# Filler matrix products on the tensor engine around the unit boundary of the recurrence phase

A Trainium2 kernel in raw Bass, reviewed for correctness before it was run.

## The reference

~~~python
import functools
import jax, jax.numpy as jnp
from jax import lax
import numpy as np
D_MODEL = 1024
BATCH = 1
SEQ = 1024
DEPTH = 1
DEC_BATCH = 8
DEC_SEQ = 4
PAST_LEN = 1024
PAGE_SIZE = 128
N_HEADS = 8
HEAD_DIM = 64
KV_HEADS = 4
ATT_WIDTH = N_HEADS * HEAD_DIM
IDX_HEADS = 8
IDX_DIM = 64
TOPK_MAX = 256
Q_BLOCK = 128
HG_HEADS = 4
HG_KDIM = 128
HG_VDIM = 128
HG_KWIDTH = HG_HEADS * HG_KDIM
HG_VWIDTH = HG_HEADS * HG_VDIM
HG_CHUNK = 64
D_FF = 2816
ROPE_THETA = 10000.0
NORM_EPS = 1e-6
_SEGMENTS = (ATT_WIDTH, KV_HEADS * HEAD_DIM, KV_HEADS * HEAD_DIM,
             IDX_HEADS * IDX_DIM, IDX_DIM, IDX_HEADS,
             HG_KWIDTH, HG_KWIDTH, HG_VWIDTH, HG_VWIDTH,
             D_MODEL, D_MODEL)
IN_COLS = sum(_SEGMENTS)
kernel_name = 'hybrid_dsa_hgrn2_macaron_step'
F32 = jnp.float32
def _split_cols(p):
    out, start = [], 0
    for width in _SEGMENTS:
        out.append(p[..., start:start + width])
        start += width
    return out
def _rms_norm(x, g):
    xf = x.astype(F32)
    y = xf * lax.rsqrt(jnp.mean(xf * xf, axis=-1, keepdims=True) + NORM_EPS)
    return (y * g.astype(F32)).astype(x.dtype)
def _rope(x, pos):
    d = x.shape[-1]
    half = d // 2
    inv = ROPE_THETA ** (-jnp.arange(half, dtype=F32) * 2.0 / d)
    ang = pos.astype(F32)[:, None] * inv[None, :]
    cos = jnp.cos(ang)[None, :, None, :]
    sin = jnp.sin(ang)[None, :, None, :]
    xf = x.astype(F32)
    x1, x2 = xf[..., :half], xf[..., half:]
    return jnp.concatenate([x1 * cos - x2 * sin, x2 * cos + x1 * sin], axis=-1).astype(x.dtype)
def _swiglu(x, w_gate, w_up, w_down):
    return (jax.nn.silu(x @ w_gate) * (x @ w_up)) @ w_down
def _idx_scores(qi, wi, ki):
    s = jnp.einsum('bthd,bsd->bths', qi.astype(F32), ki.astype(F32)) * (IDX_DIM ** -0.5)
    return jnp.einsum('bths,bth->bts', jax.nn.relu(s), wi.astype(F32))
def _gather_rows(rows, idx):
    return jax.vmap(lambda r, i: r[i])(rows, idx)
def _sparse_attend(q, ks, vs, valid):
    b, t, h, d = q.shape
    qg = q.reshape(b, t, KV_HEADS, h // KV_HEADS, d)
    logits = jnp.einsum('btgrd,btkgd->btgrk', qg, ks).astype(F32) * (d ** -0.5)
    logits = jnp.where(valid[:, :, None, None, :], logits, -jnp.inf)
    p = jax.nn.softmax(logits, axis=-1).astype(vs.dtype)
    o = jnp.einsum('btgrk,btkgd->btgrd', p, vs)
    return o.reshape(b, t, h * d).astype(q.dtype)
def _dsa_prompt(q, k, v, qi, ki, wi):
    b, t, h, d = q.shape
    topk = min(TOPK_MAX, t // 4)
    nb = t // Q_BLOCK
    key_pos = jnp.arange(t)
    def blocks(a):
        return a.reshape((b, nb, Q_BLOCK) + a.shape[2:]).swapaxes(0, 1)
    def one_block(args):
        qb, qib, wib, pb = args
        sc = _idx_scores(qib, wib, ki)
        sc = jnp.where(key_pos[None, None, :] <= pb[None, :, None], sc, -jnp.inf)
        _, sel = lax.top_k(sc, topk)
        valid = sel <= pb[None, :, None]
        return _sparse_attend(qb, _gather_rows(k, sel), _gather_rows(v, sel), valid)
    out = lax.map(one_block, (blocks(q), blocks(qi), blocks(wi), key_pos.reshape(nb, Q_BLOCK)))
    return out.swapaxes(0, 1).reshape(b, t, h * d)
def _dsa_sample(q, k, v, qi, ki, wi, *, layer, cache_k, cache_v, cache_ik, page_table):
    db, tn = q.shape[:2]
    n_pages = page_table.shape[1]
    ps = cache_k.shape[2]
    past = n_pages * ps
    total = past + tn
    topk = min(TOPK_MAX, total // 4)
    ki_past = cache_ik[layer, page_table].reshape(db, past, IDX_DIM)
    ki_all = jnp.concatenate([ki_past.astype(ki.dtype), ki], axis=1)
    qpos = past + jnp.arange(tn)
    sc = _idx_scores(qi, wi, ki_all)
    sc = jnp.where(jnp.arange(total)[None, None, :] <= qpos[None, :, None], sc, -jnp.inf)
    _, sel = lax.top_k(sc, topk)
    valid = sel <= qpos[None, :, None]
    from_past = (sel < past)[..., None, None]
    sp = jnp.minimum(sel, past - 1)
    phys = jax.vmap(lambda pt, i: pt[i])(page_table, sp // ps)
    slot = sp % ps
    ns = jnp.clip(sel - past, 0, tn - 1)
    ks = jnp.where(from_past, cache_k[layer, phys, slot].astype(k.dtype), _gather_rows(k, ns))
    vs = jnp.where(from_past, cache_v[layer, phys, slot].astype(v.dtype), _gather_rows(v, ns))
    return _sparse_attend(q, ks, vs, valid)
def _gla_recurrence(q, k, v, logf, s0):
    b, t, h, kd = q.shape
    vd = v.shape[-1]
    c = HG_CHUNK if t % HG_CHUNK == 0 else t
    n = t // c
    def to_chunks(a):
        return a.astype(F32).reshape(b, n, c, h, a.shape[-1]).transpose(1, 0, 3, 2, 4)
    causal = jnp.tril(jnp.ones((c, c), dtype=bool))
    def step(S, inp):
        qc, kc, vc, gc = inp
        G = jnp.cumsum(gc, axis=2)
        o_inter = jnp.einsum('bhtk,bhkv->bhtv', qc * jnp.exp(G), S)
        diff = G[:, :, :, None, :] - G[:, :, None, :, :]
        decay = jnp.exp(jnp.where(causal[:, :, None], diff, -jnp.inf))
        A = jnp.einsum('bhtsk,bhsk->bhts', qc[:, :, :, None, :] * decay, kc)
        o = o_inter + jnp.einsum('bhts,bhsv->bhtv', A, vc)
        G_last = G[:, :, -1:, :]
        S = jnp.exp(G_last[:, :, 0, :])[..., None] * S + jnp.einsum('bhsk,bhsv->bhkv', kc * jnp.exp(G_last - G), vc)
        return S, o
    S, o = lax.scan(step, s0.astype(F32), (to_chunks(q), to_chunks(k), to_chunks(v), to_chunks(logf)))
    o = o.transpose(1, 0, 3, 2, 4).reshape(b, t, h, vd)
    return o, S
def _hgrn2_branch(hq, hf, hi, hg, lb, s0, hg_norm):
    b, t, _ = hq.shape
    q = jax.nn.silu(hq.astype(F32)).reshape(b, t, HG_HEADS, HG_KDIM) * (HG_KDIM ** -0.5)
    z = hf.astype(F32).reshape(b, t, HG_HEADS, HG_KDIM)
    lbh = lb.reshape(HG_HEADS, HG_KDIM)
    f = lbh + (1.0 - lbh) * jax.nn.sigmoid(z)
    k = (1.0 - lbh) * jax.nn.sigmoid(-z)
    v = hi.astype(F32).reshape(b, t, HG_HEADS, HG_VDIM)
    o, S = _gla_recurrence(q, k, v, jnp.log(f), s0)
    o = _rms_norm(o, hg_norm) * jax.nn.silu(hg.astype(F32).reshape(b, t, HG_HEADS, HG_VDIM))
    return o.reshape(b, t, HG_VWIDTH).astype(hq.dtype), S
def _layer(x, pos, attend, s0, lb, ffn1_norm, ffn1_w_gate, ffn1_w_up, ffn1_w_down, mix_norm, w_in,
           q_norm, k_norm, hg_norm, w_branch_attn, w_branch_hgrn, w_out,
           ffn2_norm, ffn2_w_gate, ffn2_w_up, ffn2_w_down):
    b, t, _ = x.shape
    x = x + 0.5 * _swiglu(_rms_norm(x, ffn1_norm), ffn1_w_gate, ffn1_w_up, ffn1_w_down)
    h = _rms_norm(x, mix_norm)
    q, k, v, qi, ki, wi, hq, hf, hi, hg, ga, gr = _split_cols(h @ w_in)
    q = _rope(_rms_norm(q.reshape(b, t, N_HEADS, HEAD_DIM), q_norm), pos)
    k = _rope(_rms_norm(k.reshape(b, t, KV_HEADS, HEAD_DIM), k_norm), pos)
    v = v.reshape(b, t, KV_HEADS, HEAD_DIM)
    qi = _rope(qi.reshape(b, t, IDX_HEADS, IDX_DIM), pos)
    ki = _rope(ki.reshape(b, t, 1, IDX_DIM), pos)[:, :, 0]
    wi = wi * (IDX_HEADS ** -0.5)
    att = attend(q, k, v, qi, ki, wi)
    rec, S = _hgrn2_branch(hq, hf, hi, hg, lb, s0, hg_norm)
    merged = jax.nn.sigmoid(ga) * (att @ w_branch_attn) + jax.nn.sigmoid(gr) * (rec @ w_branch_hgrn)
    x = x + merged @ w_out
    x = x + 0.5 * _swiglu(_rms_norm(x, ffn2_norm), ffn2_w_gate, ffn2_w_up, ffn2_w_down)
    return x, k, v, ki, S
def setup_inputs(seed: int = 0) -> dict:
    key = jax.random.key(seed)
    ks = jax.random.split(key, 26)
    n_pages = PAST_LEN // PAGE_SIZE
    n_used = DEC_BATCH * n_pages
    n_pool = n_used + max(1, n_used // 4)
    def nrm(k, shape, scale):
        return jax.random.normal(k, shape, F32) * scale
    def gain(k, shape):
        return 1.0 + 0.02 * jax.random.normal(k, shape, F32)
    page_table = jax.random.permutation(ks[6], n_pool)[:n_used].reshape(DEC_BATCH, n_pages).astype(jnp.int32)
    return {
        'x_prompt': nrm(ks[0], (BATCH, SEQ, D_MODEL), 1.0),
        'x_sample': nrm(ks[1], (DEC_BATCH, DEC_SEQ, D_MODEL), 1.0),
        'cache_k': nrm(ks[2], (DEPTH, n_pool, PAGE_SIZE, KV_HEADS, HEAD_DIM), 1.0),
        'cache_v': nrm(ks[3], (DEPTH, n_pool, PAGE_SIZE, KV_HEADS, HEAD_DIM), 1.0),
        'cache_idx_k': nrm(ks[4], (DEPTH, n_pool, PAGE_SIZE, IDX_DIM), 1.0),
        'state_hgrn': nrm(ks[5], (DEPTH, DEC_BATCH, HG_HEADS, HG_KDIM, HG_VDIM), 0.5),
        'page_table': page_table,
        'hg_lower_bound': nrm(ks[7], (DEPTH + 1, HG_KWIDTH), 0.1),
        'ffn1_norm': gain(ks[8], (DEPTH, D_MODEL)),
        'ffn1_w_gate': nrm(ks[9], (DEPTH, D_MODEL, D_FF), D_MODEL ** -0.5),
        'ffn1_w_up': nrm(ks[10], (DEPTH, D_MODEL, D_FF), D_MODEL ** -0.5),
        'ffn1_w_down': nrm(ks[11], (DEPTH, D_FF, D_MODEL), D_FF ** -0.5),
        'mix_norm': gain(ks[12], (DEPTH, D_MODEL)),
        'w_in': nrm(ks[13], (DEPTH, D_MODEL, IN_COLS), D_MODEL ** -0.5),
        'q_norm': gain(ks[14], (DEPTH, HEAD_DIM)),
        'k_norm': gain(ks[15], (DEPTH, HEAD_DIM)),
        'hg_norm': gain(ks[16], (DEPTH, HG_VDIM)),
        'w_branch_attn': nrm(ks[17], (DEPTH, ATT_WIDTH, D_MODEL), ATT_WIDTH ** -0.5),
        'w_branch_hgrn': nrm(ks[18], (DEPTH, HG_VWIDTH, D_MODEL), HG_VWIDTH ** -0.5),
        'w_out': nrm(ks[19], (DEPTH, D_MODEL, D_MODEL), D_MODEL ** -0.5),
        'ffn2_norm': gain(ks[20], (DEPTH, D_MODEL)),
        'ffn2_w_gate': nrm(ks[21], (DEPTH, D_MODEL, D_FF), D_MODEL ** -0.5),
        'ffn2_w_up': nrm(ks[22], (DEPTH, D_MODEL, D_FF), D_MODEL ** -0.5),
        'ffn2_w_down': nrm(ks[23], (DEPTH, D_FF, D_MODEL), D_FF ** -0.5),
    }
def reference(x_prompt, x_sample, cache_k, cache_v, cache_idx_k, state_hgrn, page_table, hg_lower_bound,
              ffn1_norm, ffn1_w_gate, ffn1_w_up, ffn1_w_down, mix_norm, w_in, q_norm, k_norm, hg_norm,
              w_branch_attn, w_branch_hgrn, w_out, ffn2_norm, ffn2_w_gate, ffn2_w_up, ffn2_w_down):
    lower_bounds = jnp.cumsum(jax.nn.softmax(hg_lower_bound.astype(F32), axis=0), axis=0)
    b, t = x_prompt.shape[:2]
    db, tn = x_sample.shape[:2]
    past_len = page_table.shape[1] * cache_k.shape[2]
    pos_prompt = jnp.arange(t)
    pos_sample = past_len + jnp.arange(tn)
    s0_prompt = jnp.zeros((b, HG_HEADS, HG_KDIM, HG_VDIM), F32)
    xp, xs = x_prompt, x_sample
    kp_l, vp_l, ikp_l, sp_l, ks_l, vs_l, iks_l, ss_l = [], [], [], [], [], [], [], []
    for l in range(DEPTH):
        w = (ffn1_norm[l], ffn1_w_gate[l], ffn1_w_up[l], ffn1_w_down[l], mix_norm[l], w_in[l],
             q_norm[l], k_norm[l], hg_norm[l], w_branch_attn[l], w_branch_hgrn[l], w_out[l],
             ffn2_norm[l], ffn2_w_gate[l], ffn2_w_up[l], ffn2_w_down[l])
        xp, kp, vp, ikp, sp = _layer(xp, pos_prompt, _dsa_prompt, s0_prompt, lower_bounds[l], *w)
        attend_sample = functools.partial(_dsa_sample, layer=l, cache_k=cache_k, cache_v=cache_v,
                                          cache_ik=cache_idx_k, page_table=page_table)
        xs, ksm, vsm, iksm, ssm = _layer(xs, pos_sample, attend_sample, state_hgrn[l], lower_bounds[l], *w)
        kp_l.append(kp); vp_l.append(vp); ikp_l.append(ikp); sp_l.append(sp.astype(x_prompt.dtype))
        ks_l.append(ksm); vs_l.append(vsm); iks_l.append(iksm); ss_l.append(ssm.astype(state_hgrn.dtype))
    return (xp, xs,
            jnp.stack(kp_l), jnp.stack(vp_l), jnp.stack(ikp_l), jnp.stack(sp_l),
            jnp.stack(ks_l), jnp.stack(vs_l), jnp.stack(iks_l), jnp.stack(ss_l))
_drawn_inputs = setup_inputs
def setup_inputs(seed=0):
    import zlib
    import numpy as np
    out = dict(_drawn_inputs(seed))
    spreads = {}
    factors = {'ffn1_norm': 5.712,
     'mix_norm': 2.728,
     'q_norm': 195.067,
     'k_norm': 27.711,
     'hg_norm': 26.901,
     'ffn2_norm': 29.979,
     'cache_k': 3.312,
     'cache_v': 3.433,
     'cache_idx_k': 3.528}
    for name, (base, spread) in spreads.items():
        noise = np.random.default_rng([zlib.crc32(name.encode()), seed]).standard_normal(out[name].shape)
        drawn = base * np.exp(spread * noise) if base else spread * noise
        out[name] = __import__('jax').numpy.asarray(drawn.astype(out[name].dtype))
    for name, factor in factors.items():
        out[name] = (out[name] * factor).astype(out[name].dtype)
    return out
~~~

## The kernel before

This version passed the check below.

Parts that the change does not touch are left out, as marked.

~~~python
import math
from contextlib import ExitStack
import numpy as np
import concourse.bass as bass
from concourse import mybir
from concourse.bass import DynSlice
F32 = mybir.dt.float32
F32R = mybir.dt.float32r
I32 = mybir.dt.int32
ACT = mybir.ActivationFunctionType
ALU = mybir.AluOpType
AX = mybir.AxisListType
P = 128
D = 1024
KD = D // P
SEQ = 1024
TILES = SEQ // P
TT = TILES + 1
DB, DT = 8, 4
NS = DB * DT
T = SEQ + NS
CH = 352
NCH = T // CH
TP = 1152
CHW = 384
CHUNK = [(0, 384), (384, 384), (768, 288)]
FF = 2816
NFF = FF // P
PAIRS = NFF // 2
EPS = 1e-6
UNIT = 1024
class Scope:
# ... lines 33 to 39 left out
    def __exit__(self, *a):
        self.blocks.close()
        for sem in self.cleared:
            self.nc.release_semaphore(sem)
# ... lines 44 to 46 left out
    def sb(self, name, shape, dt=F32, side=None, align=32):
        return self.stack.enter_context(self.nc.sbuf_tensor(f"{self.tag}_{name}", shape, dt, side=side, align_bytes=align))
    def ps(self, name, shape, dt=F32):
        return self.stack.enter_context(self.nc.psum_tensor(f"{self.tag}_{name}", shape, dt))
    def sem(self, name):
        self.sems.append(self.nc.alloc_semaphore(name=f"{self.tag}_{name}"))
# ... lines 53 to 59 left out
def split_product(nc, out, w_hi, w_lo, x_hi, x_lo, first, last):
    nc.tensor.matmul(out, w_hi, x_hi, start=first, stop=False)
    nc.tensor.matmul(out, w_hi, x_lo, start=False, stop=False)
    return nc.tensor.matmul(out, w_lo, x_hi, start=False, stop=last)
def idle_products(nc, out, ident, count):
    for _ in range(count):
        nc.tensor.matmul(out, ident[:, :], ident[:, :], start=True, stop=True)
RAW = 3
QS = 2 * NCH
OUTS_PER = NCH * KD
LOGS = "natural_log_exp_and_others"
# ... lines 71 to 84 left out
def feed_forward(nc, tag, xT, hhi, hlo, gain, w_gate, w_up, w_down, ident, ones, x_in=None, gain_row=None, next_gain=None,
                 y_out=None, constants=None, x_out=None, given=None, hand=None):
    HALF = KD // 2
    LAST = PAIRS - 1
    E0 = NCH if x_in is not None else 0
    S0 = NCH if x_in is not None else 1
    with Scope(nc, tag) as s:
# ... lines 92 to 586 left out
        def _(pe):
# ... lines 588 to 683 left out
            else:
                for e in range(S0, NCH):
                    sums(e)
                idle_products(nc, gu[:, 1, 1, 0:P], ident, 16)
                for q in range(3):
                    gate_up(0, q)
# ... lines 690 to 726 left out
HD = 64
HEADS, KV = 8, 4
CW = 256
SROW = P - NS
CHUNKS = [("v", 768, 0), ("q", 0, 0), ("hv", 2632, 0), ("q", 256, 2), ("hv", 2888, CW), ("k", 512, 0), ("qi", 1024, 0),
          ("qk", 1280, 2)]
LEAD = 3
PLAIN = [(c, n) for c in (0, 2, 4) for n in range(TT)]
NORMED = [(c, n) for c in (1, 3, 5) for n in range(TT)]
STEPS = PLAIN[:LEAD] + [step for j in range(3 * TT - LEAD) for step in (NORMED[j], PLAIN[j + LEAD])]
STEPS += [step for n in range(LEAD) for step in (NORMED[3 * TT - LEAD + n], (6, n))]
STEPS += [(6, n) for n in range(LEAD, TT)] + [(7, n) for n in range(TT)]
LOAD_AT = {1: 2, 5: 3, 12: 4, 16: 5, 25: 6, 40: 7}
SPLIT_AT = {0: 1, 6: 2, 10: 3, 17: 4, 22: 5, 35: 6, 57: 7}
WS = 4
KI_COLS = HD + HEADS
QK = CW + KI_COLS
# ... lines 744 to 756 left out
def token_projections(nc, hhi, hlo, w_in, q_gain, k_gain, cos, sin, ident, qT_d, kT_d, qiT_d, kiT_d, wi_d, hv_d,
                      k_prompt, k_sample, v_prompt, v_sample, ki_prompt, ki_sample, table, page_table, idx_pages, idx_pages_in,
                      cache_idx_k, hand):
    NC = len(CHUNKS)
    M = NC * TT
    KEEP_LATER = 4
    with Scope(nc, "tok") as s:
# ... lines 764 to 782 left out
        proj = s.ps("proj", [P, 4, 512])
        turned = s.ps("turned", [P, 2, 4, P])
        w_loaded = [s.sem(f"w_loaded{n}") for n in range(2)]
        tables_in, table_in = s.sem("tables_in"), s.sem("table_in")
# ... lines 787 to 897 left out
        def _(pe):
            def turn(m):
# ... lines 900 to 905 left out
                for b in range(2):
                    last = nc.tensor.transpose(turned[:, x % 2, b, :], out[:, m % 4, b * P:(b + 1) * P], ident[:, :])
                if kind(m) == "qk":
                    last = nc.tensor.transpose(turned[:, x % 2, 2, :], ki_out[:, STEPS[m][1] % 2, 0:2 * HD], ident[:, :])
                last.then_inc(turn_done, 1)
            idle_products(nc, proj[:, 3, 0:P], ident, 6)
            for m in range(M):
                c, n = STEPS[m]
# ... lines 914 to 932 left out
        def _(act):
# ... lines 934 to 943 left out
            def keep(m):
# ... lines 945 to 954 left out
                to, cols = (slice(n * P, (n + 1) * P), slice(0, P)) if n < TILES else (slice(SEQ, T), slice(SROW, P))
                last = nc.scalar.activation(stage[:, at % 2, :, to], turned[:, x, 0:2, cols], ACT.Copy)
                if kind(m) == "qk":
                    last = nc.scalar.activation(stage[:, 1 - at % 2, 0, to], turned[:, x, 2, cols], ACT.Copy)
                last.then_inc(kept_done, 1)
            act.wait_ge(hand.first_in, 16)
# ... lines 961 to 1053 left out
SLABS = TILES - 2 + 1
TOPK = 256
PAGES = 8
PS = 128
PAST = PAGES * PS
SW = PAST + DT
PADB = P + DT
FLOOR = -3.0e38
MASKED = -1.0e30
N_POOL = 80
SLOTS = 4
# ... lines 1065 to 1078 left out
def index_scores(nc, scores, qiT_d, kiT_d, wi_d, pages, pages_in, same_token, new_floor, ident, first, weights):
    with Scope(nc, "idx") as s:
# ... lines 1081 to 1097 left out
        big = s.ps("big", [P, 6 * 512])
        turned = s.ps("turned", [P, 2, 512])
        q_in = [s.sem(f"q_in{n}") for n in range(2)]
        q_hi_done, q_lo_done = s.sem("q_hi_done"), s.sem("q_lo_done")
# ... lines 1102 to 1161 left out
        def _(pe):
            def turn(b):
# ... lines 1164 to 1167 left out
                for x in range(2):
                    for g in range(4):
                        for half in range(2):
                            last = nc.tensor.matmul(turned[half * HD:(half + 1) * HD, x, g * PS:(g + 1) * PS],
                                                    pages[:, PAGES * b + 4 * x + g, :], ident[:, :], start=True, stop=True)
                    last.then_inc(page_turned, 1)
# ... lines 1174 to 1181 left out
            turn(0)
            idle_products(nc, big[:, 0:P], ident, 12)
            turn(1)
            idle_products(nc, big[:, 0:P], ident, 8)
            pe.wait_ge(wide_lo_done, 1)
            for b in range(DB):
# ... lines 1188 to 1201 left out
                last.then_inc(seq_scored, 1)
            idle_products(nc, turned[:, 0, 0:P], ident, 16)
            pe.wait_ge(sel_in, 16)
            pe.wait_ge(sample_part, 2)
# ... lines 1206 to 1210 left out
            for a, (t, h) in enumerate(steps):
# ... lines 1212 to 1224 left out
                last.then_inc(head_scored, 1)
            idle_products(nc, turned[:, 0, 0:P], ident, 28)
        def split_hi(t):
            nc.scalar.wait_ge(q_in[t % 2], 64 * (t // 2))
# ... lines 1229 to 1232 left out
        def _(act):
            for b in range(DB):
                for x in range(2):
                    cols = slice(x * 512, (x + 1) * 512)
                    act.wait_ge(page_turned, 2 * b + x + 1)
                    if b >= 2:
                        act.wait_ge(seq_scored, b - 1)
                    nc.scalar.activation(past_hi[:, b % 2, cols], turned[:, x, :], ACT.Copy).then_inc(past_hi_done, 1)
                if b == 0:
                    act.wait_ge(spread_done, 1)
# ... lines 1243 to 1269 left out
        def _(dve):
# ... lines 1271 to 1275 left out
            for b in range(DB):
                for x in range(2):
                    cols = slice(x * 512, (x + 1) * 512)
                    dve.wait_ge(past_hi_done, 2 * b + x + 1)
                    nc.vector.tensor_tensor(past_lo[:, b % 2, cols], turned[:, x, :], past_hi[:, b % 2, cols],
                                            ALU.subtract).then_inc(past_lo_done, 1)
                if b == 0:
# ... lines 1283 to 1308 left out
SECTIONS = [("silu", 1608, 2, 0), ("silu", 3144, 2, 4), ("forget", 2120, 2, 8), ("gate", 3656, 8, 16)]
FEATS = 32
# ... lines 1311 to 1460 left out
def attention(nc, mixed_d, masks, pages, first_pages_in, table, qT_d, kT_d, v_prompt, v_sample, cache_k, cache_v, causal, own,
              ident, values_in):
    SP_PAGES = 5
    PAGE_SHARES = 4
    LAST_SHARE = 16
    with Scope(nc, "att") as s:
# ... lines 1467 to 1493 left out
        big = s.ps("big", [P, 6 * 512])
        turned = s.ps("turned", [P, 2, 512])
        names = ("q_new", "k_new", "k0", "k1", "v", "v_new", "causal", "own")
        loaded = {n: s.sem(f"{n}_in") for n in names}
# ... lines 1498 to 1515 left out
        PAIR = HEADS // 2
# ... lines 1517 to 1524 left out
        SCALE = HD ** -0.5
# ... lines 1526 to 1624 left out
        def _(pe):
            def turn(b):
# ... lines 1627 to 1630 left out
                for f in range(4):
# ... lines 1632 to 1634 left out
                    for g in range(4):
                        last = nc.tensor.transpose(turned[:, x, g * PS:(g + 1) * PS],
                                                   pages[:, PAGES * (b % SLOTS) + 4 * x + g, f // 2 * P:(f // 2 + 1) * P], ident[:, :])
                    last.then_inc(page_turned, 1)
# ... lines 1639 to 1658 left out
            def score(a):
# ... lines 1660 to 1672 left out
                last.then_inc(scored, 1)
            idle_products(nc, turned[:, 0, 0:P], ident, 22)
            pe.wait_ge(s_logits, 2)
            score(0)
            score(1)
            for f in range(4):
# ... lines 1679 to 1681 left out
                for g in range(4):
                    last = nc.tensor.transpose(turned[:, x, g * P:(g + 1) * P],
                                               probs[:, G, (4 * x + g) * PS:(4 * x + g + 1) * PS], ident[:, :])
                last.then_inc(page_turned, 1)
# ... lines 1686 to 1718 left out
            def turn_probs(a):
# ... lines 1720 to 1724 left out
                for j in range(m):
                    last = nc.tensor.transpose(turned[:, 0, j * P:(j + 1) * P], probs[:, room(a), j * P:(j + 1) * P], ident[:, :])
                last.then_inc(low_turned, 1)
                if t:
                    if a:
                        pe.wait_ge(high_ready, high_before(a))
                    for j in range(m, t + 1):
                        last = nc.tensor.transpose(turned[:, 1, (j - m) * P:(j - m + 1) * P],
                                                   probs[:, room(a), j * P:(j + 1) * P], ident[:, :])
                    last.then_inc(high_turned, 1)
# ... lines 1735 to 1748 left out
            def mix_tiles(a, tiles):
                t = tile(steps[a][0])
                n = a % HEADS // 2
                G = n // 2
# ... lines 1753 to 1782 left out
        def _(act):
            act.wait_ge(spread_done, 1)
            for b in range(DB):
                for G in range(2):
                    act.wait_ge(page_turned, 4 * b + 2 * G + 2)
                    if b >= 2:
                        act.wait_ge(seq_scored, b - 1)
                    nc.scalar.activation(past[:, b % 2, G, 512:1024], turned[:, 1, :], ACT.Copy).then_inc(high_kept, 1)
                if b + SLOTS < DB:
                    load_pages(act, cache_k, b + SLOTS, pages_in, range(SP_PAGES, PAGES))
# ... lines 1793 to 1809 left out
            for G in range(2):
                act.wait_ge(page_turned, 4 * DB + 2 * G + 2)
                nc.scalar.activation(s_probsT[:, G, 4:8, :].rearrange("p a b -> p (a b)"), turned[:, 1, :], ACT.Copy
                                     ).then_inc(high_kept, 1)
            act.wait_ge(s_new, 2)
            for a in range(len(steps) + 6):
# ... lines 1816 to 1824 left out
                if 2 <= a <= len(steps) + 1 and tile(steps[a - 2][0]) >= 1:
# ... lines 1826 to 1830 left out
                    nc.scalar.activation(probsT[:, (a - 2) % 4, m:t + 1, :],
                                         turned[:, 1, 0:(t + 1 - m) * P].rearrange("p (a b) -> p a b", b=P), ACT.Copy
                                         ).then_inc(high_ready, 1)
                if a == LAST_SHARE + 1:
# ... lines 1835 to 1840 left out
        def _(dve):
# ... lines 1842 to 1846 left out
            for b in range(DB):
                for G in range(2):
                    dve.wait_ge(page_turned, 4 * b + 2 * G + 1)
                    if b >= 2:
                        dve.wait_ge(seq_scored, b - 1)
                    nc.vector.tensor_copy(past[:, b % 2, G, 0:512], turned[:, 0, :]).then_inc(low_kept, 1)
            dve.wait_ge(seq_scored, DB)
            for G in range(2):
# ... lines 1855 to 1881 left out
            for G in range(2):
                dve.wait_ge(page_turned, 4 * DB + 2 * G + 1)
                nc.vector.tensor_copy(s_probsT[:, G, 0:4, :].rearrange("p a b -> p (a b)"), turned[:, 0, :]
                                      ).then_inc(low_kept, 1)
            dve.wait_ge(new_turned, 1)
            nc.vector.tensor_copy(new_probsT[:, :, :].rearrange("p a b -> p (a b)"), out_ps[0:NS, 0:2 * P]
                                  ).then_inc(new_kept, 1)
            for a in range(len(steps) + 6):
# ... lines 1890 to 1897 left out
                if 2 <= a <= len(steps) + 1:
# ... lines 1899 to 1902 left out
                    nc.vector.tensor_copy(probsT[:, (a - 2) % 4, 0:n, :],
                                          turned[:, 0, 0:n * P].rearrange("p (a b) -> p a b", b=P)).then_inc(low_ready, 1)
                if a - 1 in out_steps:
                    i = out_steps.index(a - 1)
# ... lines 1907 to 1910 left out
HG = 4
LEVELS = [64, 32, 16, 8, 4, 2, 1]
NL = len(LEVELS) + 1
LATE = NL - 2
UW = SEQ // 2 + NS
def recurrence(nc, mixed_d, feat_d, hv_d, state_in, state_prompt, state_sample, bound, hg_gain, resets, level_masks,
               ident, ones, xT, x_d, x_in, w_raw, load_first):
    RING = 4
    HALF_AT = (0, 4 * HD)
    with Scope(nc, "hg") as s:
        f = s.sb("f", [P, T])
        G = s.sb("G", [P, T])
# ... lines 1923 to 1938 left out
        S = s.sb("S", [P, 2, P])
# ... lines 1940 to 1957 left out
        o_ps = s.ps("o_ps", [P, 512])
        turned = s.ps("turned", [P, 512])
        kd_ps, st_ps = turned[:, 0:P], turned[:, P:2 * P]
        sum_ps = s.ps("sum_ps", [P, 2, 512])
        tmp = sq
# ... lines 1963 to 1985 left out
        UNITS = 2 * HG
        CHUNKS_OF = (range(0, TILES // 2), range(TILES // 2, TT))
        COLS = (slice(0, SEQ // 2), slice(SEQ // 2, T))
        WIDTH = (SEQ // 2, T - SEQ // 2)
# ... lines 1990 to 1992 left out
        HALVES = 2 * TILES + 1
# ... lines 1994 to 2036 left out
        LAST = 2 * HG - 1
        ENDS = ((slice(SEQ // 2, SEQ), slice(0, SEQ // 2)), (slice(SEQ, T), slice(SEQ // 2, WIDTH[1])))
# ... lines 2039 to 2124 left out
        def _(pool):
# ... lines 2126 to 2136 left out
            def gated(h, u):
                V = 2 * h + u
# ... lines 2139 to 2160 left out
        def _(act):
# ... lines 2162 to 2165 left out
            def logs(h, u):
                U = 2 * h + u
# ... lines 2168 to 2176 left out
            def total_decay(h, u):
                U = 2 * h + u
# ... lines 2179 to 2184 left out
            def decays(h, u, passes):
                U = 2 * h + u
# ... lines 2187 to 2286 left out
        def _(dve):
# ... lines 2288 to 2306 left out
            def scan(h, u):
                U = 2 * h + u
# ... lines 2309 to 2315 left out
            def distances(h, u, passes):
                U = 2 * h + u
# ... lines 2318 to 2341 left out
            def carried_queries(h, u):
                U = 2 * h + u
# ... lines 2344 to 2348 left out
            def queries(h, u, passes):
                U = 2 * h + u
# ... lines 2351 to 2430 left out
                dve.wait_ge(tail_step, 4 * x + 2)
                nc.vector.tensor_scalar(tmp[:, at], tmp[:, at], -0.5, 1.5, ALU.mult, ALU.add).then_inc(tail_step, 1)
                dve.wait_ge(tail_step, 4 * x + 4)
                nc.vector.tensor_tensor(rec[:, cols], rec[:, cols], tmp[:, at], ALU.mult).then_inc(rec_ready, 1)
            def factor(h, u):
                V, w = 2 * h + u, WIDTH[u]
                dve.wait_ge(multiplied, 2 * V + 2)
                nc.vector.tensor_scalar(tmp[:, 0:w], tmp[:, 0:w], -0.5, 1.5, ALU.mult, ALU.add).then_inc(factor_ready, 1)
            def norm(h, u):
                V, w = 2 * h + u, WIDTH[u]
                dve.wait_ge(root_ready, V + 1)
                wait(dve, rec_stored[u], 16 * h)
                dve.wait_ge(gain_ready, 1)
                nc.vector.scalar_tensor_tensor(rec[:, COLS[u]], oT[:, COLS[u]], gain[:, 1:2], root[:, 0:w], ALU.mult,
                                               ALU.mult).then_inc(normed, 1)
            def unit(h, u, after, before, beyond):
                for j, (n, nxt) in enumerate(following(h, u, after)):
                    if n < TILES:
                        state(h, n)
                    else:
                        if not after:
                            end_variance(0)
                        new_states(h)
                    last = n == CHUNKS_OF[u][-1]
                    if after and j == 0:
                        distances(*after, (0, 2, 3))
                    if before and j == 1:
                        variance(*before)
                    if after and j == 1:
                        distances(*after, (5,))
                    if after and j == 2:
                        queries(*after, (2, 3, 4))
                    if before and j == 3:
                        factor(*before)
                    if u == 1 and j == 3:
                        decayed_states(h)
                    if beyond and last:
                        forget(*beyond)
                    if after and j == 3:
                        queries(*after, (6,))
                    if nxt and not last:
                        mask(*nxt)
                    if after and j == 0:
                        distances(*after, (4,))
                    if after and j == 1:
                        distances(*after, (6,))
                        carried_queries(*after)
                    if after and j == 2:
                        queries(*after, (5, 7))
                    if after and j == 3:
                        queries(*after, (1,))
                    if before and j == 3:
                        norm(*before)
                    if nxt and last:
                        mask(*nxt)
                    if beyond and last:
                        scan(*beyond)
            forget(0, 0)
            scan(0, 0)
            distances(0, 0, (0, *range(2, LATE + 1)))
            carried_queries(0, 0)
            queries(0, 0, (*range(2, LATE + 1), LATE + 1, 1))
            forget(0, 1)
            mask(0, 0)
            dve.wait_ge(gain_in, 16)
            nc.vector.tensor_scalar(gain[:, 1:2], gain[:, 0:1], float(P) ** -0.5, None, ALU.mult).then_inc(gain_ready, 1)
            scan(0, 1)
            heads_one_by_one(unit)
            end_norm(0)
            end_variance(1)
            end_norm(1)
        @block.tensor
        def _(pe):
            def pair_products(h, n):
                w = P if n < TILES else NS
                for i, x in halves_of(n):
                    if i < RING:
                        wait(pe, masked, masked_through(h - 1, HALVES - 1))
                    else:
                        pe.wait_ge(masked, masked_through(h, i - RING))
                    for y, lo, c in products_of(n, x):
                        moving = qL[:, y - 1, n * HD:n * HD + c] if y < NL else q[:, tile(n)]
                        last = nc.tensor.matmul(pairs[0:w, i % RING, lo:lo + c], kL[:, min(y - 1, LATE), tile(n)], moving,
                                                start=True, stop=True)
                    last.then_inc(pairs_done, 1)
            def turn(h, n):
                w = P if n < TILES else NS
                wait(pe, kdT_ready, TT * h + n)
                wait(pe, S_ready, TILES * h + n)
                nc.tensor.transpose(kd_ps[0:w, :], kd[:, tile(n)], ident[:, :]).then_inc(kd_turned, 1)
            def states(h, n):
                for u in range(2):
                    if n == CHUNKS_OF[u][0]:
                        pe.wait_ge(hv_loaded[u], 16 * (u + 1) * (h + 1))
                pe.wait_ge(kdT_ready, TT * h + n + 1)
                if n < TILES:
                    wait(pe, S_ready, TILES * h + n)
                    nc.tensor.matmul(st_ps, kdT[:, n % 2, :], hv[:, n, :], start=True, stop=True
                                     ).then_inc(st_done, 1)
                else:
                    pe.wait_ge(var_ready, 2 * h + 1)
                    pe.wait_ge(own_in, 16 * DB)
                    for x in range(2):
                        last = nc.tensor.matmul(sum_ps[:, x, :], kdT[:, n % 2, :],
                                                own_v[:, h, 4 * x:4 * x + 4, :].rearrange("p a b -> p (a b)"),
                                                start=True, stop=True)
                    last.then_inc(new_done, 1)
            def outputs(h, n, nxt):
                w = P if n < TILES else NS
                o, kept = o_ps[:, 0:w], attn[:, n % 2 if n < TILES else 2, :]
                wait(pe, o_kept, TT * h + n)
                carried = 0 < n < TILES
                if carried:
                    pe.wait_ge(S_ready, TILES * h + n)
                    nc.tensor.matmul(o, S[:, (n + 1) % 2, :], q_in[:, tile(n)], start=True, stop=False)
                order = halves_of(n) if carried else halves_of(n)[::-1]
                for i, x in order:
                    if nxt and (i, x) == order[-1]:
                        turn(*nxt)
                    pe.wait_ge(masked, masked_through(h, i))
                    for y, lo, c in products_of(n, x)[::1 if carried else -1]:
                        part = kept[:, HALF_AT[x] + lo:HALF_AT[x] + lo + c]
                        if y == NL:
                            last = nc.tensor.matmul(o, hv[:, n, :], part, start=not carried, stop=carried)
                        else:
                            last = nc.tensor.matmul(half(o, y, 1), hv[:, n, :], blocks(part, y), start=False, stop=(n == 0 and y == 1))
                if n == TILES:
                    pe.wait_ge(st_loaded, 16 * h + 16)
                    for b in range(DB):
                        if b % 2 == 0:
                            idle_products(nc, pairs[:, 3, 0:P], ident, 3)
                        last = nc.tensor.matmul(o[:, DT * b:DT * (b + 1)], st[:, b, :],
                                                q_in[:, SEQ + DT * b:SEQ + DT * (b + 1)], start=False, stop=(b == DB - 1))
                last.then_inc(o_done, 1)
            def sums(h, u):
                V, w = 2 * h + u, WIDTH[u]
                pe.wait_ge(squared, V + 1)
                wait(pe, var_ready, V)
                if u == 1:
                    pe.wait_ge(new_ready, h + 1)
                for x in range(u + 1):
                    c = w // (u + 1)
                    last = nc.tensor.matmul(sum_ps[:, x, 0:c], ones[:, :], sq[:, x * c:(x + 1) * c], start=True, stop=True)
                last.then_inc(summed, 1)
            def end_sums(x):
                at = ENDS[x][1]
                pe.wait_ge(squared, LAST + x + 1)
                nc.tensor.matmul(pairs[:, 1 + x, 0:at.stop - at.start], ones[:, :], sq[:, at], start=True, stop=True
                                 ).then_inc(summed, 1)
            def ready(h, u):
                if h == u == 0:
                    pe.wait_ge(zeroed, 1)
                pe.wait_ge(qL_ready, (NL - 1) * (2 * h + u + 1))
            def unit(h, u, after, before, beyond):
                for n, nxt in following(h, u, after):
                    last = n == CHUNKS_OF[u][-1]
                    if nxt and not last:
                        pair_products(*nxt)
                    outputs(h, n, None if last else nxt)
                    if nxt and last:
                        ready(*after)
                        pair_products(*nxt)
                        turn(*nxt)
                    if nxt:
                        states(*nxt)
                    if not after and n >= TILES - 1:
                        end_sums(n - TILES + 1)
                    if before and n == CHUNKS_OF[u][0]:
                        sums(*before)
                    elif n == 0:
                        for x in range(2):
                            nc.tensor.matmul(sum_ps[:, x, :], ident[:, :], kL[:, LATE, COLS[0]], start=True, stop=True)
            idle_products(nc, sum_ps[:, 0, 0:P], ident, 48)
            for n in range(1, NL - 1):
                pe.wait_ge(qL_ready, n)
                idle_products(nc, sum_ps[:, 0, 0:P], ident, 3)
            ready(0, 0)
            turn(0, 0)
            pair_products(0, 0)
            states(0, 0)
            heads_one_by_one(unit)
            idle_products(nc, turned[:, 0:P], ident, 24)
def load_branch_weights(engine, w_attn, w_hgrn, raw, w_loaded, n, u):
    wa = w_attn.rearrange("(G g r d) n -> g d G r n", G=2, g=2, r=2)
    wr = w_hgrn.rearrange("(k p) n -> p k n", p=P)
    halves = raw[:, u, :].rearrange("p (m k f) -> p m k f", m=2, k=4)
    for g in range(2):
        for G in range(2):
            engine.dma_start(halves[g * HD:(g + 1) * HD, 0, 2 * G:2 * G + 2, :], wa[g][:, G, :, DynSlice(n * P, P)]
                             ).then_inc(w_loaded[u], 16)
    engine.dma_start(halves[:, 1, :, :], wr[:, :, DynSlice(n * P, P)]).then_inc(w_loaded[u], 16)
def merge(nc, xT, x_in, mixed_d, feat_d, w_attn, w_hgrn, w_out, raw, w_loaded, ident, ones, end, w_gate, w_up, end_gain):
    RING = 3
    with Scope(nc, "merge") as s:
        bhi = end.branches[:, 0:8 * T].rearrange("p (a b) -> p a b", b=T)
        blo = end.branches[:, 8 * T:16 * T].rearrange("p (a b) -> p a b", b=T)
        square_sums = end.square_sums
        mhi = s.sb("mhi", [P, KD, T], F32R)
        mlo = s.sb("mlo", [P, KD, T], F32R)
        whi = s.sb("whi", [P, 2, UNIT], F32R)
        wlo = s.sb("wlo", [P, 2, UNIT], F32R)
        branch = s.sb("branch", [P, RING, 2, CH])
        gates_room = s.sb("gates", [P, 3, CH])
        both = square_sums[:, 0:2 * CH].rearrange("p (a b) -> p a b", a=2)
        gates = [[gates_room[:, 0, :], gates_room[:, 1, :]], [gates_room[:, 2, :], square_sums[:, 2 * CH:3 * CH]]]
        SQUARES = 2 * RING
        squares = branch[:, :, :, :].rearrange("p a b c -> p (a b) c")
        end_raw = gates_room[:, :, :].rearrange("p a b -> p (a b)")[:, 0:UNIT]
        var = square_sums[:, 0:CHW]
        free = branch[:, :, :, :].rearrange("p a b c -> p (a b c)")
        root, tmp = free[:, 0:CHW], free[:, 2 * CH:2 * CH + CHW]
        ps = s.ps("ps", [P, 2, 2, 512])
        out_ps = s.ps("out_ps", [P, 4, 512])
        branch_in = [s.sem(f"branch_in{n}") for n in range(RING)]
        gates_in = [s.sem(f"gates_in{n}") for n in range(2)]
        b_hi_done, b_lo_done = s.sem("b_hi_done"), s.sem("b_lo_done")
        w_hi_done, w_lo_done = s.sem("w_hi_done"), s.sem("w_lo_done")
        mult_done = s.sem("mult_done")
        ps_done, gated, summed, m_hi_done, m_lo_done = (s.sem("ps_done"), s.sem("gated"), s.sem("summed"),
                                                        s.sem("m_hi_done"), s.sem("m_lo_done"))
        out_done, out_added = s.sem("out_done"), s.sem("out_added")
        squared, gathered, last_gathered = s.sem("squared"), s.sem("gathered"), s.sem("last_gathered")
        var_summed, var_ready, logged, rooted, refined = (s.sem("var_summed"), s.sem("var_ready"), s.sem("logged"),
                                                          s.sem("rooted"), s.sem("refined"))
        block = s.block()
        parts = [(c, j) for c in range(NCH) for j in range(4)]
        def part_of(x, c, j):
            return x[:, 2 * j:2 * j + 2, c * CH:(c + 1) * CH]
        wo = w_out.rearrange("(k p) n -> p k n", p=P)
        def pairs(engine, body):
            body(0, 0, 0, True)
            with engine.Fori(1, 4) as i:
                body(0, i, i, False)
            with engine.Fori(0, 4) as i:
                body(1, i, i + 4, False)
        @block.sync
        def _(sp):
            def load_part(n):
                c, j = parts[n]
                if n >= RING:
                    sp.wait_ge(b_lo_done, n - RING + 1)
                sp.dma_start(branch[:, n % RING, :, :], part_of(mixed_d.rearrange("b p t -> p b t"), c, j)
                             ).then_inc(branch_in[n % RING], 16)
            def load_gates(i, y, first=False):
                u, c = y // 3, y % 3
                if not first:
                    sp.wait_ge(gated, 12 * i + 2 * y - 2)
                for m in range(2):
                    sp.dma_start(gates[y % 2][m],
                                 feat_d[DynSlice(16 + 8 * m + 2 * i + u, 1)][:, :, c * CH:(c + 1) * CH
                                                                             ].rearrange("a p t -> (a p) t")
                                 ).then_inc(gates_in[y % 2], 16)
            for n in range(8):
                load_part(n)
            load_gates(0, 0, True)
            load_gates(0, 1, True)
            for n in range(8, 12):
                load_part(n)
            for y in range(2, 6):
                load_gates(0, y)
            with sp.Fori(1, 4) as i:
                for y in range(6):
                    load_gates(i, y)
            sp.wait_ge(ps_done, 24)
            sp.wait_ge(gated, 48)
            sp.dma_start(end.gain[:, :], end_gain).then_inc(end.gain_in, 16)
            for u in range(4):
                if u:
                    sp.wait_ge(end.w_lo_done, u)
                sp.dma_start(end_raw.rearrange("p (k f) -> p k f", k=KD), gate_or_up(w_gate, w_up, 0, u)).then_inc(end.loaded, 16)
        @block.gpsimd
        def _(pool):
            s.clear_retired(pool)
            def body(kind, i, pair, first):
                for u in range(2):
                    if first:
                        continue
                    pool.wait_ge(w_lo_done, 2 * pair + u - 1)
                    if kind == 0:
                        load_branch_weights(pool, w_attn, w_hgrn, raw, w_loaded, 2 * i + u, u)
                    else:
                        pool.dma_start(raw[:, u, :].rearrange("p (k f) -> p k f", k=KD), wo[:, :, (2 * i + u) * P:(2 * i + u + 1) * P]
                                       ).then_inc(w_loaded[u], 16)
                        if 2 * i + u >= 5:
                            gather(2 * i + u - 4)
            def gather(m):
                for c in range(NCH):
                    n = NCH * (m - 1) + c
                    acc = square_sums[:, c * CH:(c + 1) * CH]
                    pool.wait_ge(squared, n + NCH + 1)
                    if n >= NCH:
                        pool.wait_ge(gathered, n - NCH + 1)
                    nc.gpsimd.tensor_tensor(acc, acc, squares[:, n % SQUARES, :], ALU.add).then_inc(gathered, 1)
            body(0, 0, 0, True)
            with pool.Fori(1, 4) as i:
                body(0, i, i, False)
            for i in range(4):
                body(1, i, i + 4, False)
            gather(4)
            gather(5)
        @block.scalar
        def _(act):
            def hi(u):
                nc.scalar.activation(whi[:, u, :], raw[:, u, :], ACT.Copy).then_inc(w_hi_done, 1)
            def square(m):
                for c in range(NCH):
                    n = NCH * (m - 1) + c
                    act.wait_ge(out_added, n + NCH + 1)
                    if n >= SQUARES:
                        act.wait_ge(gathered, n - SQUARES + 1)
                    dst = squares[:, n % SQUARES, :] if m else square_sums[:, c * CH:(c + 1) * CH]
                    nc.scalar.activation(dst, xT[:, m, c * CH:(c + 1) * CH], ACT.Square).then_inc(squared, 1)
            def last_square(n):
                act.wait_ge(out_added, 18 + n + 1)
                act.wait_ge(gathered, 15)
                nc.scalar.activation(squares[:, n, :], xT[:, KD - 2 + n % 2, n // 2 * CH:(n // 2 + 1) * CH], ACT.Square
                                     ).then_inc(squared, 1)
            def end_hi(u):
                act.wait_ge(end.loaded, 16 * u + 16)
                nc.scalar.activation(end.whi[:, u, :], end_raw, ACT.Copy).then_inc(end.w_hi_done, 1)
            for n, (c, j) in enumerate(parts):
                act.wait_ge(branch_in[n % RING], 16 * (n // RING) + 16)
                nc.scalar.activation(part_of(bhi, c, j), branch[:, n % RING, :, :], ACT.Copy).then_inc(b_hi_done, 1)
                if n in (0, 5):
# ... lines 2755 to 2879 left out
        def _(pe):
            def body(kind, i, pair, first):
                for u in range(2):
                    pe.wait_ge(w_lo_done, 2 * pair + u + 1)
                    for c in range(NCH):
# ... lines 2885 to 2897 left out
                        else:
# ... lines 2899 to 2906 left out
                            last.then_inc(out_done, 1)
            idle_products(nc, out_ps[:, 3, 0:P], ident, 14)
            body(0, 0, 0, True)
            with pe.Fori(1, 4) as i:
# ... lines 2911 to 2927 left out
OUTS = [("y_prompt", (1, SEQ, D)), ("y_sample", (DB, DT, D)), ("k_prompt", (1, 1, SEQ, KV, HD)), ("v_prompt", (1, 1, SEQ, KV, HD)),
        ("idx_k_prompt", (1, 1, SEQ, HD)), ("hgrn_prompt", (1, 1, HG, P, P)), ("k_sample", (1, DB, DT, KV, HD)),
        ("v_sample", (1, DB, DT, KV, HD)), ("idx_k_sample", (1, DB, DT, HD)), ("hgrn_sample", (1, DB, HG, P, P))]
def build(nc, a, o):
    scratch = {name: nc.dram_tensor(f"scratch_{name}", shape, F32).ap()
# ... lines 2933 to 3002 left out
GAINS = ('mix_norm', 'ffn2_norm')
def shape_tables():
    half = HD // 2
    inv = (10000.0 ** (-np.arange(half) * 2.0 / HD)).astype(np.float32)
    pos = np.concatenate([np.arange(SEQ), np.zeros(P - NS), SEQ + np.tile(np.arange(DT), DB)]).astype(np.float32)
# ... lines 3008 to 3025 left out
def kernel(**inputs):
# ... lines 3027 to 3042 left out
    for name, v in arrays.items():
        a[name[3:]] = nc.dram_tensor(name, v.shape, mybir.dt.from_np(v.dtype), kind="ExternalInput").ap()
    o = {}
    for name, shape in OUTS:
        o[name] = nc.dram_tensor(f"out_{name}", shape, F32, kind="ExternalOutput").ap()
# ... lines 3048 to 3051 left out
~~~

## The change

At the last chunk of each half-head unit, the tensor engine waits for the next unit's scaled queries and then for the turned decayed keys, and its clock can fall back during those gaps. The change issues three identity products before `ready(*after)` and three more after `turn(*nxt)`, so the array stays busy through both waits. The products go to columns 256 to 383 of `turned`, which neither `kd_ps` nor `st_ps` occupies, and nothing reads them. No semaphore is added and the results should be unchanged.

~~~diff
--- before.py
+++ after.py
@@ -2587,11 +2587,13 @@
                     if nxt and not last:
                         pair_products(*nxt)
                     outputs(h, n, None if last else nxt)
                     if nxt and last:
+                        idle_products(nc, turned[:, 2 * P:3 * P], ident, 3)
                         ready(*after)
                         pair_products(*nxt)
                         turn(*nxt)
+                        idle_products(nc, turned[:, 2 * P:3 * P], ident, 3)
                     if nxt:
                         states(*nxt)
                     if not after and n >= TILES - 1:
                         end_sums(n - TILES + 1)
~~~

## The check

The check is the build for the chip, then a run in the instruction-level simulator with its race detector on. The run must end, and the outputs must be finite and agree with the reference within bounds. The ways it can end:

A. it passes
B. a data race: two accesses to the same memory (SBUF, PSUM or DRAM) that nothing orders, a PSUM bank conflict among them
C. a semaphore race: a wait that different increments can meet, or an increment or clear that is not ordered with a wait and can change what the wait sees
D. deadlock or hang: instructions wait on each other for ever, whether the build finds the cycle, the simulator stops, or the run times out
E. NaN or inf turns up in an output or on the way
F. wrong values: finite, but they differ from the reference by more than the check allows
G. a read of memory that was never written or still holds another tile's data, or an access out of bounds
H. the build refuses the kernel: no space, an operand or instruction that the hardware rules do not allow, or a check of the builder such as low-precision accumulation
I. the chip stops the program with an error

## The review, before the run

**Target of the new writes.** `turned = s.ps("turned", [P, 512])` is fp32, so it is exactly one 2 KiB bank on all 128 partitions. `kd_ps, st_ps = turned[:, 0:P], turned[:, P:2 * P]` take columns 0–255, and the filler takes columns 256–383. The bytes are disjoint, but the bank and all four quadrants are shared. The Trainium skill's PSUM page says a TensorE write and a VectorE or ScalarE read in one bank and quadrant must not overlap, even at disjoint columns. So the filler must be ordered against every reader of `kd_ps` and `st_ps`.

**How the old code kept the bank safe.** `turn` waits `kdT_ready` at `TT * h + n` and also `S_ready` at `TILES * h + n`. The second wait is not needed for the columns of `kd_ps`; it keeps the transpose away from the read of `st_ps`. `states` waits `kdT_ready` at `TT * h + n + 1` before it writes `st_ps`. So at most one of PE and the bank's readers is active at a time.

**Second filler, after `turn(*nxt)`.** The transpose signals `kd_turned`, and the engine that makes `kdT` may then read `kd_ps`. PE goes straight into three products on the same bank with no wait. The next PE wait covering that read is `pe.wait_ge(kdT_ready, TT * h + n + 1)` inside `states(*nxt)`, after the filler. The reader waits for the transpose, not for the filler. Nothing orders the two, and both become runnable at the same moment. This happens at every unit boundary that has a `nxt`, first in unit (0,0) with `nxt = (0, 4)`. This place deserves the least trust.

**First filler, before `ready(*after)`.**
- For u = 0 the last chunk is n = 3. `states(h, 3)` has written `st_ps`, and DVE's `state(h, 3)` reads it.
- `outputs(h, 3, None)` waits `S_ready` at `TILES * h + 3`, which covers only states 0–2. It also waits for the mask of chunk 3, which DVE issues in the n = 2 iteration, before `queries(5, 7)` and before `state(h, 3)`.
- The wait that would cover it, `S_ready >= TILES * h + 4`, sits in `turn(h, 4)`, after the filler. This is a second unordered pair on the bank.
- For u = 1 the last chunk is n = 8. DVE issues `state(h, 7)` before the mask of chunk 8, which `outputs(h, 8)` awaits. `kd_ps` of chunk 8 was read before `states(h, 8)`. That boundary is closed for the first filler only.

**Comparison with fillers that passed.** `pairs[:, 3, 0:P]` at n = 8 uses a bank whose last half (i = 15) was already masked, since `outputs(h, 7)` waited for it. The final `turned[:, 0:P]` filler runs after all readers of the bank are done. Both differ from the new ones.

**Checked and safe.**
- Semaphores: no increment or wait was added, so counts and progress are as before, and no new cycle exists.
- Accumulation: `start=True` clears the bank's written bits, but `kd_ps` and `st_ps` are each written by one-shot products, so no open group in this bank loses its sum.
- Space: `pairs` 4, `o_ps` 1, `turned` 1 and `sum_ps` 2 make eight banks, as before.
- Shapes: `ident` 128×128 into [128, 128] fp32 matches the existing helper calls.
- Columns 256–383 are never read, so values cannot change by address and nothing unwritten is read.

The one remaining escape would be a race detector that compares only bytes and ignores banks.

Chances: A 0.09, B 0.86, C 0.01, D 0.01, E 0.005, F 0.01, G 0.005, H 0.005, I 0.005.

Forecast: B

## The result

The version failed with a data race.

~~~text
PsumBankConflict: PSUM bank conflict (core 0): PE WRITE(hg_turned) and the earlier DVE READ(hg_turned) both use PSUM bank 5, partitions 0-31, and nothing orders them: the earlier instruction is DVE instruction #1843 and engine PE is only synchronized with DVE instructions through #1840. Two engines may not access one 2048-byte PSUM bank within the same 32-partition quadrant at the same time, reads included and whether or not their bytes overlap (here partitions 0-127 on DVE and 0-127 on PE): the bank is one single-ported RAM per partition and the hardware does not arbitrate. On trn2 the NEFF runs to completion and NRT reports TRAINIUM_NC_ERROR_TYPE_PSUM_COLLISION (NRT_EXEC_COMPLETED_WITH_ERR, code 1004), a colliding read can return corrupted data and a colliding Activation or DVE write is mostly dropped; measured for every pairing of a PE write, an Activation read or write and a DVE read or write in one block, clean across quadrants and across banks. Order the two with a semaphore wait, or put them on different banks. (neuron-cc's scheduler fences such pairs, in a pass concourse does not run; Tile serializes the accesses to each PSUM bank.)
Prior Instruction I-15791 : DVE TensorScalarPtr wait:S[hg_o_done]>=3 out=[dt.float32@hg_S_set+128:[[256, 128], [1, 128]]] in=[dt.float32@hg_S_set:[[256, 128], [1, 128]], dt.float32@hg_eG_set+511:[[1056, 128], [1, 1]], dt.float32@hg_turned_set+128:[[512, 128], [1, 128]]] op0=AluOpType.mult reverse0=False op1=AluOpType.add reverse1=False apply_transpose=False is_tensor_scalar_addr=False is_scalar_tensor_tensor=True is_tensor_tensor_scan=False negate_second_output=False  update:S[hg_S_ready]++1
Current Instruction I-16645 :  PE Matmult out=[dt.float32@hg_turned_set+256:[[512, 128], [1, 128]]] in=[dt.float32@core_ident_set:[[128, 128], [1, 128]], dt.float32@core_ident_set:[[128, 128], [1, 128]]] start_tensor_calc=True stop_tensor_calc=True tile_size=(128, 128) tile_position=(0, 0) 
~~~

## The repair

A later version passed the same check. Against the failing version:

~~~diff
--- before.py
+++ after.py
@@ -2582,23 +2582,23 @@
                     pe.wait_ge(zeroed, 1)
                 pe.wait_ge(qL_ready, (NL - 1) * (2 * h + u + 1))
             def unit(h, u, after, before, beyond):
                 for n, nxt in following(h, u, after):
                     last = n == CHUNKS_OF[u][-1]
                     if nxt and not last:
                         pair_products(*nxt)
                     outputs(h, n, None if last else nxt)
                     if nxt and last:
-                        idle_products(nc, turned[:, 2 * P:3 * P], ident, 3)
+                        idle_products(nc, pairs[:, 3, 0:P], ident, 3)
                         ready(*after)
                         pair_products(*nxt)
                         turn(*nxt)
-                        idle_products(nc, turned[:, 2 * P:3 * P], ident, 3)
+                        idle_products(nc, pairs[:, 3, 0:P], ident, 3)
                     if nxt:
                         states(*nxt)
                     if not after and n >= TILES - 1:
                         end_sums(n - TILES + 1)
                     if before and n == CHUNKS_OF[u][0]:
                         sums(*before)
                     elif n == 0:
                         for x in range(2):
                             nc.tensor.matmul(sum_ps[:, x, :], ident[:, :], kL[:, LATE, COLS[0]], start=True, stop=True)
~~~

## Which parts matter

Each of these was run through the same check:

- only the part of the repair at lines 2591 to 2591 (from `idle_products(nc, turned[:, 2 * P:3 * P], ident, 3)`) of the failing version: failed with a data race ("PsumBankConflict: PSUM bank conflict (core 0): Activation READ(hg_turned) and the earlier PE WRITE(hg_turned) both use PSUM bank 5, partitions 0-31, and nothing orders them: the earlier instruction is PE instruction #10729 and engine Activation is only synchronized with PE instructions through #10726. Two engines may not access one 2048-byte PSUM bank within the same 32-partition quadrant at the same time, reads included and whether or not their bytes overlap (here partitions 0-127 on PE and 0-127 on Activation): the bank is one single-ported RAM per par")
- only the part of the repair at lines 2595 to 2595 (from `idle_products(nc, turned[:, 2 * P:3 * P], ident, 3)`) of the failing version: failed with a data race, as before

## Why

The fault is the destination of both added calls, `idle_products(nc, turned[:, 2 * P:3 * P], ident, 3)`. `turned` is [P, 512] fp32, one 2 KiB PSUM bank. It also holds `kd_ps` (columns 0–127) and `st_ps` (columns 128–255). Using free columns does not make the access separate, because the rule is per bank and 32-partition quadrant. A filler there needs the same ordering against readers as a write to `kd_ps` or `st_ps`.

**First filler: the printed message.** The DVE instruction reads `hg_turned_set+128`, which is `st_ps`. It reads `hg_eG_set+511`, the last column of chunk 3, and waits `o_done` for 3, the number of outputs done after chunks 0 to 2 of head 0. So it is the state update of chunk 3 in unit (0,0).

PE reaches its last chunk, n = 3, and runs `outputs(0, 3, None)`. That waits `S_ready` for 3, which covers states 0 to 2, and waits the mask of chunk 3. DVE issues that mask in the n = 2 iteration. After it come `queries(*after, (5, 7))` and then `state(h, 3)`.

The message's numbers agree. PE is synchronised through #1840 and the read is #1843, leaving room for two query passes in between if each is one instruction (their bodies are left out). PE then issues the filler with no further wait. Any wait that covers the read stands after the filler, at the latest the `S_ready` wait for 4 inside `turn(*nxt)`, behind `ready(*after)` and `pair_products(*nxt)`. That same wait orders the second filler behind this read, so the printed message belongs to the first filler.

**Second filler: shown by the part run.** With only the first filler moved, the check reports an Activation read of `hg_turned` against an earlier PE write. Activation is synchronised with PE through #10726 and the write is #10729. That fits a transpose followed by three fillers: `turn` increments `kd_turned` on the transpose, the reader of `kd_ps`, as far as the ids show, waits for nothing after that, and the fillers follow at once. PE's covering wait, `kdT_ready` at `TT * h + n + 1`, stands later in `states(*nxt)`.

**The repair.** Both lines are needed. Moving only the first leaves the Activation conflict, and moving only the second leaves the original one. Both calls now write `pairs[:, 3, 0:P]`, a different bank whose reader is already ordered:

- With two halves per chunk below 8 (`HALVES = 2 * TILES + 1`), half i uses slot `i % RING`, RING = 4. At n = 3 the last user of slot 3 is half 7, and `outputs(h, 3)` has waited `masked_through(h, 7)`.
- `pair_products(h, 4)` then fills halves 8 and 9, slots 0 and 1. Slot 3 is next needed by half 11, which PE itself writes later with `start=True`.
- At n = 8 the last user of slot 3 is half 15, waited for in `outputs(h, 7)`. Halves 0 and 1 of the next head use slots 0 and 1.

So the repair cures the conflict at its source; it does not merely silence the check. No added wait is involved.

**Not settled.** The declaration of `pairs` and the bodies of `halves_of`, `mask`, `queries` and the Activation read are left out. The trip of the Activation conflict is not printed. Whether the fillers gain any time is not shown.

## On a chip

Yes, where the accesses overlap in time. The PSUM page of the Trainium skill measures a TensorE write overlapping a VectorE or ScalarE read in one bank and quadrant as `PSUM_COLLISION`, status 1004, with mostly wrong data for the colliding read, at disjoint columns too. Here those reads feed the carried state `S` and the turned keys, so results could be corrupted whenever the timing overlaps; no chip run is shown.

## The review in hindsight

The forecast was right, with the right cause. The deciding step was to treat `turned` as one bank instead of three column ranges, and then to ask of each filler which PE wait stands before it. "The wait that would cover it, `S_ready >= TILES * h + 4`, sits in `turn(h, 4)`, after the filler" is the printed conflict, and its account of DVE order (mask of chunk 3, then `queries(5, 7)`, then `state(h, 3)`) agrees with #1840 against #1843.

The review gave least trust to the second filler, while the tool reported the first filler first. Both sites were named, and the part runs show each fails by itself, so this is a matter of order only. The reader of `kd_ps`, left unnamed there because its code is left out, appears from the part run to be Activation; the message as shown does not print its columns.

Its closure of the u = 1 boundary holds. A more direct line for it was available: `turn(h, 8)` inside `outputs(h, 7)` waits `S_ready` for `TILES * h + 8`, which covers `state(h, 7)` without an argument from DVE program order.

Its remark that the `pairs[:, 3, 0:P]` filler is safe because the slot's last half was already masked describes what the repair relies on.

## What to carry to other kernels

When a throwaway product is added to keep the tensor engine busy, treat its destination as the whole PSUM bank, not the columns it writes. List every VectorE or ScalarE access to that bank, reads and writes alike. For each earlier one find, before the filler in PE's order, the wait that covers it; a PE wait just after the filler does not help. For each later one find that engine's wait that covers the last filler, such as one on it or on a product issued after it. Check also that no accumulation group is open in the bank, since `start=True` clears its written bits. Check each added call by itself, since one may race a read still pending from the previous chunk and another a read that the preceding product has just released.
